# A change to a kernel

A Trainium2 kernel in raw Bass. Each change is traced through the code before it is run; then its result is given, and at the end why.

## The inputs

From the reference program:

~~~python
D_MODEL = 1024
BATCH = 1
SEQ = 128
DEPTH = 1
DEC_BATCH = 1
DEC_SEQ = 512
PAST_LEN = 128
GRID_W = 64
N_HEADS = 6
HEAD_DIM = 64
V_DIM = 2 * HEAD_DIM
ATTN_QK_WIDTH = N_HEADS * 2 * HEAD_DIM
ATTN_V_WIDTH = N_HEADS * V_DIM
N_FOURIER_GROUPS = 4
FOURIER_GROUP_DIM = 64
FOURIER_WIDTH = N_FOURIER_GROUPS * FOURIER_GROUP_DIM
IN_WIDTH = 2 * ATTN_QK_WIDTH + ATTN_V_WIDTH + FOURIER_WIDTH + 2 * D_MODEL
N_EXPERTS = 16
CAPACITY_FACTOR = 2
D_FF = 2816
ROPE_THETA = 10000.0
Q_BLOCK = 128
EPS = 1e-6
SUBLN_EPS = 1e-5
N_MOD = 6
kernel_name = 'hybrid_diffusion_diffattn_fnet_ec'
_drawn_inputs = setup_inputs
def setup_inputs(seed: int = 0) -> dict:
    key = jax.random.key(seed)
    ks = jax.random.split(key, 32)
    f32 = jnp.float32
    nrm = lambda k, shape, s: jax.random.normal(k, shape, f32) * s
    return {
        'x_prompt': nrm(ks[0], (BATCH, SEQ, D_MODEL), 1.0),
        'x_sample': nrm(ks[1], (DEC_BATCH, DEC_SEQ, D_MODEL), 1.0),
        'c': nrm(ks[2], (DEC_BATCH, D_MODEL), 1.0),
        'cache_k': nrm(ks[3], (DEC_BATCH, DEPTH, N_HEADS, PAST_LEN, 2 * HEAD_DIM), 1.0),
        'cache_v': nrm(ks[4], (DEC_BATCH, DEPTH, N_HEADS, PAST_LEN, V_DIM), 1.0),
        'c_ctx': nrm(ks[5], (D_MODEL,), 1.0),
        'w_mod': nrm(ks[6], (DEPTH, D_MODEL, N_MOD * D_MODEL), 0.5 * D_MODEL ** -0.5),
        'b_mod': nrm(ks[7], (DEPTH, N_MOD * D_MODEL), 0.02),
        'g_pre_mix': 1.0 + nrm(ks[8], (DEPTH, D_MODEL), 0.02),
        'g_post_mix': 1.0 + nrm(ks[9], (DEPTH, D_MODEL), 0.02),
        'g_pre_ffn': 1.0 + nrm(ks[10], (DEPTH, D_MODEL), 0.02),
        'g_post_ffn': 1.0 + nrm(ks[11], (DEPTH, D_MODEL), 0.02),
        'w_in': nrm(ks[12], (DEPTH, D_MODEL, IN_WIDTH), D_MODEL ** -0.5),
        'lam_q1': nrm(ks[13], (DEPTH, HEAD_DIM), 0.1),
        'lam_k1': nrm(ks[14], (DEPTH, HEAD_DIM), 0.1),
        'lam_q2': nrm(ks[15], (DEPTH, HEAD_DIM), 0.1),
        'lam_k2': nrm(ks[16], (DEPTH, HEAD_DIM), 0.1),
        'g_subln': 1.0 + nrm(ks[17], (DEPTH, V_DIM), 0.02),
        'w_proj_attn': nrm(ks[18], (DEPTH, ATTN_V_WIDTH, D_MODEL), ATTN_V_WIDTH ** -0.5),
        'w_proj_fourier': nrm(ks[19], (DEPTH, FOURIER_WIDTH, D_MODEL), FOURIER_WIDTH ** -0.5),
        'w_out': nrm(ks[20], (DEPTH, D_MODEL, D_MODEL), D_MODEL ** -0.5),
        'w_router': nrm(ks[21], (DEPTH, D_MODEL, N_EXPERTS), D_MODEL ** -0.5),
        'w_gate': nrm(ks[22], (DEPTH, N_EXPERTS, D_MODEL, D_FF), D_MODEL ** -0.5),
        'w_up': nrm(ks[23], (DEPTH, N_EXPERTS, D_MODEL, D_FF), D_MODEL ** -0.5),
        'w_down': nrm(ks[24], (DEPTH, N_EXPERTS, D_FF, D_MODEL), D_FF ** -0.5),
    }
def setup_inputs(seed=0):
    import zlib
    import numpy as np
    out = dict(_drawn_inputs(seed))
    spreads = {}
    factors = {'g_post_ffn': 8.0, 'lam_k1': 2.902, 'lam_k2': 2.874, 'g_subln': 3.295}
    for name, (base, spread) in spreads.items():
        noise = np.random.default_rng([zlib.crc32(name.encode()), seed]).standard_normal(out[name].shape)
        drawn = base * np.exp(spread * noise) if base else spread * noise
        out[name] = __import__('jax').numpy.asarray(drawn.astype(out[name].dtype))
    for name, factor in factors.items():
        out[name] = (out[name] * factor).astype(out[name].dtype)
    return out
~~~

## The kernel

This version passes the check below. Parts that the changes do not touch are left out, as marked.

~~~python
from contextlib import ExitStack
import math
import numpy as np
import concourse.bass as bass
from concourse import mybir
F32 = mybir.dt.float32
F32R = mybir.dt.float32r
U32 = mybir.dt.uint32
I32 = mybir.dt.int32
ALU = mybir.AluOpType
ACT = mybir.ActivationFunctionType
AXX = mybir.AxisListType.X
P = 128
D = 1024
KD = D // P
LAT = 512
CTX = 128
TOK = LAT + CTX
NT = TOK // P
NL = LAT // P
H = 6
DH = 64
# ... lines 23 to 29 left out
E_ = 16
# ... lines 31 to 35 left out
CL = 2 * LAT // E_
CC = 2 * CTX // E_
CT = CL + CC
NMOD = 6
NMB = 6
NB = (NMOD * D - NMB * 512) // P
NH = NB // 2
# ... lines 43 to 48 left out
CP = 96
# ... lines 50 to 52 left out
def constants():
    tok = np.arange(LAT)
    half = DH // 4
    fr = 10000.0 ** (-np.arange(half) / half)
    ang = np.stack([np.outer(tok // GRID_W, fr), np.outer(tok % GRID_W, fr)], 1)
    cos = np.repeat(np.cos(ang)[:, :, None, :], 2, 2)
    sin = np.stack([-np.sin(ang), np.sin(ang)], 2)
    rope = np.stack([cos.reshape(LAT, DH), sin.reshape(LAT, DH)], 1)
    def dft(n):
        a = 2 * np.pi * (np.outer(np.arange(n), np.arange(n)) % n) / n
        return np.cos(a), np.sin(a)
    def seq(n):
        c, s = dft(n)
        return np.stack([c, s], 1) / math.sqrt(n * FD)
    c, s = dft(FD)
    chan = np.concatenate([np.kron(np.eye(2), c), np.kron(np.eye(2), -s)], 1)
# ... lines 69 to 76 stand in the diff
        return np.asarray(v, dtype=np.float32).reshape(-1, P).T
    parts = [np.eye(P, dtype=np.float32)]
    parts += [col(i[n]) for n in ("b_mod", "g_pre_mix", "g_post_mix", "g_pre_ffn", "g_post_ffn", "c", "c_ctx", "g_subln")]
    return np.concatenate(parts, 1)
def lam_rows(i):
    lam = np.concatenate([np.asarray(i[n])[0] for n in ("lam_q1", "lam_k1", "lam_q2", "lam_k2")])
    return np.tile(lam, (P, 1))
def router_blocks(w_router):
    return np.asarray(w_router)[0].reshape(KD, P, E_).transpose(1, 0, 2).reshape(P, KD * E_)
# ... lines 86 to 117 left out
def modulation_rows(w_mod):
    rows = np.asarray(w_mod)[0][:, NMB * 512:].T.reshape(NH, 2, P, D).transpose(0, 2, 1, 3)
    return np.ascontiguousarray(rows).reshape(NH, P, 2 * D)
def condition_rows(i):
    rows = np.concatenate([np.asarray(i["c"]).reshape(-1), np.asarray(i["c_ctx"]).reshape(-1)])
    return np.tile(rows, (P, 1))
def program(nc, a, o):
# ... lines 125 to 127 left out
    with ExitStack() as ctx:
        def at(name, off, shape, dt=F32):
            return nc.alloc_sbuf_tensor_at(name, shape, dt, offset=SB0 + off)
        def sem(name):
            return ctx.enter_context(nc.semaphore(name))
        ps = ctx.enter_context(nc.psum_tensor("ps", [P, 8, 512], F32))
        xn_dram = nc.dram_tensor("xn_dram", [4 * TOK, 256], F32)
        ysum_dram = nc.dram_tensor("ysum_dram", [TOK, D], F32)
        x1_dram = nc.dram_tensor("x1_dram", [2 * TOK, 512], F32)
        gg_dram = nc.dram_tensor("gg_dram", [2 * KD, P], F32)
        RING = 135168
# ... lines 139 to 145 left out
        x1 = at("x1", RING, [P, NT, D])
# ... lines 147 to 217 left out
        xe = at("xe", E0, [P, 3, 256])
        xs = at("xs", E0 + 47104, [P, 3, 256])
        fG = at("fG", E0 + 11264, [E_, 3, 4, 32])
        yrA, yrB = at("yrA", E0 + 4096, [P, 512]), at("yrB", E0 + 6144, [P, 512])
        xeT = at("xeT", E0 + 8192, [P, KD, CP])
# ... lines 223 to 235 left out
        idx_r, idxR = at("idx_r", E0 + 52032, [CT, 1], I32), at("idxR", E0 + 52064, [CT, E_], I32)
        idx_sB = [at(f"idx_sB{n}", E0 + 51936 + 32 * n, [CC, 1], I32) for n in range(2)]
# ... lines 238 to 250 stand in the diff
            off = S0[0]
            S0[0] += (int(np.prod(shape[1:])) * 4 + 31) // 32 * 32
            return at(name, off, shape, dt)
        par = small("par", [P, 225])
        ident, pT = par[:, 0:P], par[:, P:P + 97]
        w_r = small("w_r", [P, KD, E_])
        modT = small("modT", [P, NMOD * KD, 2])
        A1, A2 = small("A1", [P, 2, KD]), small("A2", [P, 2, KD])
        GG1, GG2 = small("GG1", [P, 2, KD]), small("GG2", [P, 2, KD])
        mhalf, one = small("mhalf", [P, 1]), small("one", [P, 1])
# ... lines 261 to 263 left out
        ss2, rs2 = small("ss2", [P, NT]), small("rs2", [P, NT])
# ... lines 265 to 268 left out
        idxT = small("idxT", [P, 3, E_], I32)
        idx_g = [small(f"idx_g{g}", [P, 1], I32) for g in range(3)]
        assert SB0 + S0[0] <= 229344, S0[0]
        G_PRE_MIX, G_POST_MIX, G_PRE_FFN, G_POST_FFN, C_COL = 48, 56, 64, 72, 80
        SH1, SC1, GT1, SH2, SC2, GT2 = (KD * i for i in range(NMOD))
# ... lines 274 to 305 left out
        y_done, y_used, x1_ready, x1_sq, x1_T = (
            sem(n) for n in ("y_done", "y_used", "x1_ready", "x1_sq", "x1_T"))
        h2_a, h2_v, lg_done, lneg_ready, lexp_ready, aff_ready, affT_done, affT_used = (
            sem(n) for n in ("h2_a", "h2_v", "lg_done", "lneg_ready", "lexp_ready", "aff_ready", "affT_done", "affT_used"))
        x2_stored = [sem(f"x2_stored{i}") for i in range(2)]
# ... lines 311 to 315 left out
        yb_low, yb_high = sem("yb_low"), sem("yb_high")
        w_ld = [sem(f"w_ld{i}") for i in range(RS)]
# ... lines 318 to 326 stand in the diff
        f_sq, f_ready, out_stored, prompt_stored = (sem(n) for n in ("f_sq", "f_ready", "out_stored", "prompt_stored"))
        ctx_summed, ld_f, ld_half = sem("ctx_summed"), sem("ld_f"), sem("ld_half")
# ... lines 329 to 335 left out
        x_mul, x_add = sem("x_mul"), sem("x_add")
        N_M1 = 4
        ROUND = [0, 2, 1, 3] + list(range(4, NMB))
        INP = [FW] + 6 * [HALF]
# ... lines 340 to 347 stand in the diff
            return slab[i] if i < 3 else slab_x if i == 3 else slab_y
        UNITS = [("f", 0, c, t) for t in (0, NL) for c in range(2)]
# ... lines 350 to 358 left out
        QK = [u for u, x in enumerate(UNITS) if x[0] in "qk"]
# ... lines 360 to 428 left out
        def home(t):
            return t if t == NL else NL - 1 - t
# ... lines 431 to 437 left out
        def val(e, per, c):
            return e[0] * per + (e[1] * per + c)
# ... lines 440 to 463 left out
        def weights(x):
# ... lines 465 to 467 left out
            m, half = pair_of[x]
# ... lines 469 to 497 left out
        def _(sp):
            sp.dma_start(par[:, :], a["small"]).then_inc(ld_par, 16)
            for t in TILES:
                src = a["x_prompt"][0] if t == NL else a["x_sample"][0, t * P:(t + 1) * P]
                sp.dma_start(x1[:, home(t), :], src).then_inc(ld_x[t], 16)
# ... lines 503 to 578 left out
            for t in LATE:
                src = a["x_prompt"][0] if t == NL else a["x_sample"][0, t * P:(t + 1) * P]
                sp.dma_start(x1[:, home(t), :], src).then_inc(ld_x[t], 16)
# ... lines 582 to 588 left out
            for n, pair in enumerate(PAIR_W):
                kind, e, G, k = pair[0]
                if n == 2:
                    sp.wait_ge(mg_ev, KD)
                    sp.dma_start(order[:, :], a["order"]).then_inc(ld_order, 16)
# ... lines 594 to 605 stand in the diff
                if n == 4 * PAIRS:
                    sp.wait_ge(gg_stored, 16)
                    rows = gg_dram[0:KD, :].rearrange("(o k) p -> o (k p)", o=1)
                    sp.dma_start(gg_l[:, :], rows.to_broadcast([P, D])).then_inc(gg_loaded, 16)
# ... lines 610 to 618 left out
                if n == RS - 1:
                    sp.wait_ge(y_used, NT)
# ... lines 621 to 633 left out
        def _(pool):
# ... lines 635 to 661 left out
            for g in range(NG):
                pool.wait_ge(o_mean, g + 1)
                n = len(GROUPS[g])
                link(pool.tensor_scalar(o_rs[:, g, 0:n], o_rs[:, g, 0:n], 1.0 / (2 * DH), SUB_EPS, ALU.mult, ALU.add))
                pool.tensor_tensor(o_rs[:, g, 0:n], o_rs[:, g, 0:n], mhalf[:, :].to_broadcast([P, n]),
                                   ALU.pow).then_inc(o_rstd, 1)
            def gather(g, done):
                rows = xn_dram[0:4 * LAT, :] if g < 2 else xn_dram[:, :]
                pool.indirect_dma_start(xe[:, g, :], None, rows,
                                        bass.IndirectOffsetOnAxis(ap=idx_g[g][:, :], axis=0)).then_inc(done, 16)
            def residual_stored(t):
# ... lines 673 to 678 stand in the diff
                rstd(rs2[:, i:i + 1], ss2[:, i:i + 1], D, EPS).then_inc(row_rs, 1)
                pool.wait_ge(xq_ready, i + 1)
                dst = xn_dram[4 * t * P:4 * (t + 1) * P, :].rearrange("(p x) d -> p (x d)", x=4)
                pool.dma_start(dst, xq[i % 2][:, :]).then_inc(x2_stored[i % 2], 16)
# ... lines 683 to 690 stand in the diff
            def scatter():
                pool.indirect_dma_start(ysum_dram[:, :], bass.IndirectOffsetOnAxis(ap=idx_r[:, :], axis=0), yr[0:CT, :], None,
                                        compute_op=ALU.add).then_inc(scattered, 16)
# ... lines 694 to 700 stand in the diff
            first_rows(1)
            pool.wait_ge(tab_set, 1)
            pool.wait_ge(gg_set, 1)
            pool.dma_start(gg_dram[:, :], ggT[:, :]).then_inc(gg_stored, 16)
            with pool.Fori(0, E_ - 2) as e:
                pool.wait_ge(xs_ready, e + 2)
# ... lines 707 to 713 stand in the diff
                pool.wait_ge(scattered, e * 16 + NT * 16)
                pool.sem_inc(pool_turn, 1)
# ... lines 716 to 769 left out
        def _(pe):
            def mm(out, lhsT, rhs, first, last, **kw):
                return pe.matmul(out, lhsT, rhs, start=first, stop=last, **kw)
# ... lines 773 to 949 left out
            def gate_piece(n):
                m, j, x, k = PIECES[n]
                half, s = 6 * m + 2 * j + x, 2 * m + j
# ... lines 953 to 1016 left out
            def out_proj(i, s0, s1):
                t = LATE[i]
                if s0 == 0:
                    if i == 0:
                        pe.wait_ge(gg_ev, 4)
                        pe.wait_ge(mg_ev, KD - 1)
                    if i >= 2:
                        pe.wait_ge(y_used, i if t == NL else i - 1)
                for s in range(s0, s1):
                    n, k = divmod(s, KD)
                    if i == 0 and n == 0:
                        pe.wait_ge(m_lo, k + 1)
                        pe.wait_ge(wo_lo_ready, k + 1)
                    out = ps[:, y_bank(i) + n, :]
                    hi, lo = mT_hi[:, t, k, :], mT_lo[:, k, t * P:(t + 1) * P]
                    mm(out, hi, wo_hi[:, k, n * 512:(n + 1) * 512], k == 0, False)
                    mm(out, lo, wo_hi[:, k, n * 512:(n + 1) * 512], False, False)
                    last = mm(out, hi, wo_lo[:, k, n * 512:(n + 1) * 512], False, k == KD - 1)
                if s1 == 2 * KD:
                    last.then_inc(y_done, 1)
# ... lines 1037 to 1045 left out
            def router(i):
                pe.wait_ge(h2_a, i + 1)
                pe.wait_ge(h2_v, i + 1)
                if i >= 1:
                    pe.wait_ge(lneg_ready, i)
                for k in range(KD):
                    last = mm(ps[:, 6, 0:E_], h2T[i % 2][:, k, :], w_g[:, cond(LATE[i]), k, :], k == 0, k == KD - 1)
                last.then_inc(lg_done, 1)
            def aff_T(i):
# ... lines 1055 to 1059 left out
                pe.transpose(dst, aff[i % 2][:, :], ident).then_inc(affT_done, 1)
            out_proj(0, 0, 16)
            out_proj(1, 0, 8)
            x1_T_(0)
            pe.wait_ge(wr_ready, 1)
            mm(ps[:, 6, 64:64 + 2 * E_], one[:, :].to_broadcast([P, P]),
               s_part[:, :, :].rearrange("p c e -> p (c e)"), True, True).then_inc(shift_done, 1)
            out_proj(1, 8, 16)
            out_proj(2, 0, 8)
            x1_T_(1)
            out_proj(2, 8, 10)
            router(0)
            out_proj(2, 10, 16)
            out_proj(3, 0, 8)
# ... lines 1074 to 1098 stand in the diff
            x1_T_(3)
            a0_rows(0)
            a0_rows(1)
            out_proj(4, 0, 2)
            aff_T(1)
            a0_rows(2)
            router(3)
            out_proj(4, 2, 5)
# ... lines 1107 to 1117 stand in the diff
            def tables_T():
                pe.transpose(ps[0:2 * KD, 4, 256:256 + P], GG2[:, :, :].rearrange("p c k -> p (c k)"), ident)
# ... lines 1120 to 1129 left out
            def gate_up(e, G):
                n = 2 * GW[G]
                for k in range(KD):
                    if k == 0 and G == 0:
                        pe.wait_ge(x_add, val(e, 2, 3))
                    if k == 0 and G == 2:
                        pe.wait_ge(hid_ready, val(e, NGRP, 1))
                    elif k == 0 and not is_first(e):
                        pe.wait_ge(hid_ready, val(e, NGRP, 0 if G == 0 else -1))
# ... lines 1139 to 1144 left out
            def down(e, G):
                pe.wait_ge(hidT_ready, val(e, NGRP, G + 1))
                if G == 0 and not is_first(e):
                    pe.wait_ge(yr_ready, val(e, 2, 0))
# ... lines 1149 to 1174 left out
            def first_part(G, ks, groups):
                n = 2 * GW[G]
                for k in ks:
                    w = arrived(("gu", 0, G, k))
                    for g in groups:
                        for x in range(4):
                            last = mm(ps[32 * x:32 * x + 32, group_bank(G) + g, 0:n], xeT[:, k, 32 * g:32 * g + 32],
                                      w[:, x * n:(x + 1) * n], k == 0, k == KD - 1)
                    if 2 in groups:
                        last.then_inc(w_used, 1)
            def context_rows():
                pe.wait_ge(tab_ready, 1)
                rows_T(3, 2).then_inc(tabT_done, 1)
# ... lines 1188 to 1214 stand in the diff
                    first_gate_up()
                else:
# ... lines 1217 to 1225 left out
        def _(act):
# ... lines 1227 to 1230 left out
            for t in TILES:
                act.wait_ge(ld_x[t], 16)
                act.activation(xn[:, t, :], x1[:, home(t), :], ACT.Square, accum_out=ssx[:, t:t + 1]).then_inc(row_sq, 1)
            def mod_copy(i):
# ... lines 1235 to 1238 left out
                act.activation(mrow[:, :], ps[:, 6 + i % 2, :], ACT.Copy).then_inc(mrow_ready, 1)
            def x_raw(k):
                act.wait_ge(xT_lat, k + 1)
                act.activation(hT[:, k, 0:LAT], ps[:, k % 4, :], ACT.Copy).then_inc(h_odd, 1)
# ... lines 1243 to 1248 left out
            for b in range(2):
                act.wait_ge(xT_ctx, b + 1)
                act.activation(hT[:, 4 * b:4 * b + 4, LAT:TOK], ps[:, b, :].rearrange("p (k t) -> p k t", k=4),
                               ACT.Copy).then_inc(h_odd, 1)
            def modulated(k, c, c0, c1):
                return act.activation(hT[:, k, c0:c1], hT[:, k, c0:c1], ACT.Identity, bias=modT[:, SH1 + k, c:c + 1],
                                      scale=A1[:, c, k:k + 1])
# ... lines 1256 to 1265 left out
            def in_high(n, piece):
# ... lines 1267 to 1272 left out
                act.activation(in_hi[n % 2][:, k:k + 2, :], in_slab[n % 2][:, k:k + 2, :], ACT.Copy).then_inc(high_ready, 1)
            def fourier_out(u):
                c0, c1 = (0, LAT) if u < 2 else (LAT, TOK)
                act.wait_ge(z_done, u + 1)
                act.activation(fT[:, u % 2, c0:c1], ps[:, bank(u), 0:c1 - c0], ACT.Copy).then_inc(z_act, 1)
            act.wait_ge(h_even, 9)
            act.wait_ge(h_odd, 11)
            for t in range(NT):
# ... lines 1281 to 1286 left out
                act.activation(hT_hi[:, :, t * P:(t + 1) * P], hT[:, :, t * P:(t + 1) * P], ACT.Copy).then_inc(hh_ready, 1)
# ... lines 1288 to 1295 left out
            def t_copy(j):
                act.wait_ge(t_done, j + 1)
                b = ps[:, 4 + j % 2, 0:HALF].rearrange("p (h t) -> p h t", h=3)
                kind, _, half, t = UNITS[QK[j]]
                h0 = 3 * half
                if kind == "q":
                    act.activation(qT[:, h0:h0 + 3, t * P:(t + 1) * P], b, ACT.Copy, scale=DH ** -0.5).then_inc(t_ev, 1)
                else:
                    act.activation(kT[:, h0:h0 + 3, P + t * P:2 * P + t * P], b, ACT.Copy).then_inc(t_ev, 1)
# ... lines 1305 to 1382 left out
            def half_tanh(n):
# ... lines 1384 to 1391 left out
                act.activation(buf[:, x * HT:(x + 1) * HT], ps[:, 5 + n % 3, 0:HT], ACT.Tanh, scale=0.5).then_inc(sig_done, 1)
# ... lines 1393 to 1413 left out
            for h in range(H):
                act.activation(oT_hi[:, h, :], oT[:, h, :], ACT.Copy).then_inc(high_ready, 1)
# ... lines 1416 to 1418 left out
            def scale_rows():
# ... lines 1420 to 1422 left out
                for b in range(4):
                    act.activation(ggrow[:, b // 2, (b % 2) * 512:(b % 2 + 1) * 512], ps[:, 4 + b, :],
                                   ACT.Copy).then_inc(gg_ev, 1)
            def merged_high(m):
                act.wait_ge(mg_ev, m + 1)
                act.wait_ge(gate_done, 6 * KD)
                act.activation(mT_hi[:, :, m, :], mT[:, m, :].rearrange("p (t c) -> p t c", c=P), ACT.Copy).then_inc(m_hi, 1)
            def out_high(k):
                act.wait_ge(ld_wo, 16)
                act.activation(wo_hi[:, k, :], wo_sb[:, k, :], ACT.Copy).then_inc(wo_hi_ready, 1)
# ... lines 1433 to 1441 left out
            def y_square(i):
                act.wait_ge(y_done, i + 1)
# ... lines 1444 to 1450 left out
            def quarters(i):
                act.wait_ge(row_rs, residual_rs(i))
                if i >= 2:
                    act.wait_ge(x2_stored[i % 2], 16 * (i // 2))
                dst = xq[i % 2][:, :].rearrange("p (x f c) -> p f x c", x=4, f=KD)
                src = x1[:, home(LATE[i]), :].rearrange("p (f x c) -> p f x c", f=KD, x=4)
                act.activation(dst, src, ACT.Copy, scale=rs2[:, i:i + 1]).then_inc(xq_ready, 1)
            def h2_high(i):
# ... lines 1459 to 1461 left out
                act.activation(h2T[i % 2][:, 4:KD, :], ps[:, 5, :].rearrange("p (k t) -> p k t", k=4), ACT.Copy).then_inc(h2_a, 1)
            def l_exp(i):
                act.wait_ge(lneg_ready, i + 1)
                if i >= 2:
                    act.wait_ge(affT_done, i - 1)
                    act.wait_ge(a0_ready, i - 1)
# ... lines 1468 to 1478 left out
            x1_square(3)
            l_exp(2)
# ... lines 1481 to 1495 stand in the diff
            quarters(4)
            l_exp(4)
            def silu(e, G):
                act.wait_ge(w_used, used_up("gu", e, G))
                if G > 0 or not is_first(e):
                    act.wait_ge(hid_ready, val(e, NGRP, G))
                b = group_bank(G)
                act.activation(sil[:, :, 0:GW[G]], ps[:, b:b + 3, 0:GW[G]], ACT.Silu).then_inc(sil_ready, 1)
            def result_out(e):
                act.wait_ge(w_used, used_up("d", e, 2))
                act.wait_ge(scattered, val(e, 16, 16 * NT))
                for n in range(2):
                    last = act.activation(yr[0:CL, 512 * n:512 * n + 512], ps[CL * n:CL * n + CL, 3, :], ACT.Copy,
                                          scale=gA[CL * n:CL * n + CL, bass.ds(number(e), 1)])
                last.then_inc(yr_ready, 1)
                for n in range(2):
                    last = act.activation(yr[CL:CT, 512 * n:512 * n + 512], ps[32 * n:32 * n + CC, 4, :], ACT.Copy,
                                          scale=gB[32 * n:32 * n + CC, bass.ds(number(e), 1)])
# ... lines 1514 to 1540 left out
            rows = gg_dram[KD:2 * KD, :].rearrange("(o k) p -> o (k p)", o=1)
            act.dma_start(gg_c[:, :], rows.to_broadcast([P, D])).then_inc(gg_loaded, 16)
# ... lines 1543 to 1549 left out
            act.activation(yb[0:64, :], ps[64:128, 4, :], ACT.Copy).then_inc(yb_low, 1)
# ... lines 1551 to 1555 left out
            act.activation(f_dump[:, 0:512], yrA[:, :], ACT.Square, scale=D ** -0.5, accum_out=ssz[:, 0:1]).then_inc(f_sq, 1)
        @block.vector
        def _(dve):
# ... lines 1559 to 1563 left out
            for t in TILES:
                dve.wait_ge(row_rs, TILES.index(t) + 1)
                dve.tensor_scalar(xn[:, t, :], x1[:, home(t), :], rsx[:, t:t + 1], None, ALU.mult).then_inc(xn_ready, 1)
# ... lines 1567 to 1571 left out
            def mod_sum(i):
# ... lines 1573 to 1575 left out
                dve.tensor_reduce(modT[:, m:m + 4, :], parts[:, :, 0:2, :], AXX, ALU.add).then_inc(mod_summed, 1)
# ... lines 1577 to 1639 left out
            def rotate(j, u):
                kind, n, half, t = UNITS[u]
# ... lines 1642 to 1794 left out
            for m in range(KD):
# ... lines 1796 to 1804 left out
                dve.tensor_tensor(mT[:, m, :], mT[:, m, :], t_pa[:, :], ALU.add).then_inc(mg_ev, 1)
# ... lines 1806 to 1825 left out
            def residual(i):
# ... lines 1827 to 1832 left out
                dve.scalar_tensor_tensor(row[i % 2][:, :], ps[:, b:b + 2, :].rearrange("p b n -> p (b n)"),
                                         rsy[:, i:i + 1], ggrow[:, cond(t), :], ALU.mult, ALU.mult).then_inc(y_used, 1)
                dve.wait_ge(y_used, i + 1)
                dve.tensor_tensor(x1[:, home(t), :], x1[:, home(t), :], row[i % 2][:, :], ALU.add).then_inc(x1_ready, 1)
# ... lines 1837 to 1841 left out
            def l_max(i):
# ... lines 1843 to 1846 left out
                dve.tensor_reduce(lneg[:, i:i + 1], lg[i % 2][:, :], AXX, ALU.max, negate=True).then_inc(lneg_ready, 1)
            def affinity(i):
# ... lines 1849 to 1852 left out
                if i < NL:
                    dve.wait_ge(aff_ready, i + 1)
                    dve.tensor_copy(a0[:, i:i + 1], aff[i % 2][:, 0:1]).then_inc(a0_ready, 1)
            def choose(work, n, c0, r, more):
                v8, i8 = topv[:, c0 + 8 * r:c0 + 8 * r + 8], topi[:, c0 + 8 * r:c0 + 8 * r + 8]
                link(dve.max(v8, work[:, 0:n]))
                link(dve.max_index(i8, v8, work[:, 0:n]))
                if more:
                    link(dve.match_replace(work[:, 0:n], v8, work[:, 0:n], -1.0))
# ... lines 1862 to 1873 left out
            def compare(t, n0, n1, slot, op, within=None):
# ... lines 1875 to 1880 left out
                else:
                    done = dve.scalar_tensor_tensor(out, there, a0[:, t:t + 1], within, op, ALU.mult,
                                                    accum_out=counts5[:, t, slot:slot + 1])
# ... lines 1884 to 1889 left out
            link(dve.memset(counts5[:, :, :], 0.0))
            dve.wait_ge(ld_order, 16)
            dve.wait_ge(a0_spread, 2)
            compare(0, 0, 2, 0, ALU.is_gt)
            compare(0, 0, 1, 3, ALU.is_equal, earlier)
# ... lines 1895 to 1900 stand in the diff
            compare(1, 2, 3, 1, ALU.is_gt)
            compare(2, 0, 2, 4, ALU.is_ge)
            compare(2, 2, 3, 1, ALU.is_gt)
            compare(2, 2, 3, 3, ALU.is_equal, earlier)
            affinity(3)
            dve.wait_ge(a0_spread, 4)
            for t in range(NL):
                compare(t, 3, 4, 2, ALU.is_gt)
            compare(3, 0, 2, 4, ALU.is_ge)
            compare(3, 2, 3, 0, ALU.is_ge)
# ... lines 1911 to 1923 stand in the diff
                dve.tensor_tensor(dst, src, gain_, ALU.mult).then_inc(x_mul, 1)
            def shifted(c, g0, g1):
# ... lines 1926 to 1954 stand in the diff
            link(dve.tensor_copy(work_c[:, :], ps[0:E_, 7, P:2 * P]))
            for r in range(CC // 8):
                choose(work_c, CTX, CL, r, r < CC // 8 - 1)
            for x in range(4):
                for n in range(2):
                    last = dve.tensor_scalar(fG[:, 2, x, CC * n:CC * (n + 1)], topi[:, CL:CT], 4.0, float(4 * LAT + x),
                                             ALU.mult, ALU.add)
            link(last)
            dve.sem_inc(tab_ready, 1)
# ... lines 1964 to 1970 stand in the diff
                    last = dve.tensor_scalar(fG[:, g, x, :], topi[:, 32 * g:32 * g + 32], 4.0, float(x), ALU.mult, ALU.add)
# ... lines 1972 to 1979 stand in the diff
            for n in range(2):
                dve.tensor_scalar(fA[:, n * CL:(n + 1) * CL], topf[:, 0:CL], 2.0, float(n), ALU.mult, ALU.add)
                dve.tensor_scalar(fB[:, n, :], topf[:, CL:CT], 2.0, float(n), ALU.mult, ALU.add)
                dve.tensor_copy(vA[:, n * CL:(n + 1) * CL], topv[:, 0:CL])
            for n in range(4):
                last = dve.tensor_copy(vB[:, 32 * n:32 * n + CC], topv[:, CL:CT])
# ... lines 1986 to 1990 left out
            for n in range(2):
                dve.tensor_scalar(idx_oB[n][:, :], ps[0:CC, 4, (5 + n) * E_ - 1:(5 + n) * E_], -2.0 * LAT, None, ALU.add)
            dve.tensor_copy(ggT[:, :], ps[0:2 * KD, 4, 256:256 + P]).then_inc(gg_set, 1)
            dve.tensor_copy(gA[:, :], ps[:, 4, 2 * E_:3 * E_])
            dve.tensor_copy(idxR[:, :], ps[0:CT, 4, 6 * E_:7 * E_])
# ... lines 1996 to 2009 stand in the diff
                dve.wait_ge(sil_ready, val(e, NGRP, G + 1))
                if G > 0 or not is_first(e):
                    dve.wait_ge(hidT_ready, val(e, NGRP, G))
                n, b = GW[G], group_bank(G)
                dve.tensor_tensor(hid[:, :, 0:n], sil[:, :, 0:n], ps[:, b:b + 3, n:2 * n], ALU.mult).then_inc(hid_ready, 1)
            def turned(e, G):
                dve.wait_ge(hid_ready, val(e, NGRP, G + 1))
                dve.transpose(hidT[G][:, :, :], hid[:, :, 0:GW[G]]).then_inc(hidT_ready, 1)
            def result_sum(e):
                dve.wait_ge(w_used, used_up("d", e, 2))
                dve.tensor_copy(yb[CL:CT, :], ps[CL + 32:CT + 32, 4, :]).then_inc(yb_high, 1)
                dve.wait_ge(yb_high, val(e, 1, 1))
                dve.wait_ge(yb_low, val(e, 1, 1))
                scale = gB[CL:CT, bass.ds(number(e), 1)]
                dve.scalar_tensor_tensor(yr[CL:CT, 0:512], ps[CL:CT, 4, :], scale, yr[CL:CT, 0:512], ALU.mult, ALU.add)
                dve.scalar_tensor_tensor(yr[CL:CT, 512:D], yb[CL:CT, :], scale, yr[CL:CT, 512:D],
                                         ALU.mult, ALU.add).then_inc(yr_ready, 1)
# ... lines 2027 to 2041 left out
            def finish(i):
# ... lines 2043 to 2047 left out
                dve.tensor_tensor(fin[t][:, :], fin[t][:, :], x1[:, home(t), :], ALU.add).then_inc(f_ready, 1)
# ... lines 2049 to 2070 left out
            def both_halves(i, n, m):
# ... lines 2072 to 2074 left out
                dve.scalar_tensor_tensor(rsz[0:2 * m, n:n + 1], ssz[0:2 * m, n:n + 1], EPS, ssw[0:2 * m, n:n + 1],
                                         ALU.add, ALU.add).then_inc(z_sum, 1)
            def finished(i, n, p, z, zg, zx):
                dve.wait_ge(f_rs, NT + i + 1)
                dve.scalar_tensor_tensor(z[0:p, :], zg[0:p, :], rsz[0:p, n:n + 1], zx[0:p, :], ALU.mult,
                                         ALU.add).then_inc(f_ready, 1)
            dve.wait_ge(ctx_summed, 1)
            dve.scalar_tensor_tensor(yrB[0:64, :], ps[0:64, 4, :], gB[0:64, e:e + 1], zfB[:, :], ALU.mult,
                                     ALU.add).then_inc(z_ready, 1)
            dve.wait_ge(z_ready, 1)
            dve.wait_ge(yb_low, E_)
            dve.scalar_tensor_tensor(yrB[0:64, :], yb[0:64, :], gB[0:64, e:e + 1], yrB[0:64, :], ALU.mult, ALU.add).then_inc(z_ready, 1)
# ... lines 2087 to 2091 left out
            dve.scalar_tensor_tensor(yrA[:, :], ps[:, 3, :], gA[:, e:e + 1], zfA[:, :], ALU.mult, ALU.add).then_inc(z_ready, 1)
# ... lines 2093 to 2129 left out
~~~

## The check

Each version is built for the chip and then run in the instruction-level simulator with its race detector on. The run must end, and the outputs must be finite and agree with the reference within bounds. A version can fail by a data race, a semaphore race, a deadlock, NaN or inf, wrong values, a read of memory that it has not written, or a refusal by the build. The simulator fills memory that was never written with NaN and refuses most reads of bytes that still belong to an earlier tile. The race detector takes semaphore waits and drains, with what follows from them, as order. Queue order serves between TensorE's matmuls and transposes, except in the row-tile case below; on another engine it does not order a compute instruction's write after an earlier compute instruction's read, whatever the distance. It also counts as data races, when nothing orders them, two engines on one PSUM bank and 32-partition quadrant, reads included; two matmuls from different row tiles of one tiling mode into one bank and quadrant; and two Pool instructions in which different Q7 cores both read or both write the same 16 partitions, the cores being counted from each operand's start partition. A wait on an engine's compute instruction covers its earlier compute instructions. Most reads of SBUF or PSUM bytes last written under another tensor's name are refused, padding included.

## Change 1, to the kernel above

~~~diff
--- before.py
+++ after.py
@@ -69,8 +69,11 @@
     rope = rope.reshape(NL, P, 2 * DH).transpose(1, 0, 2)
     long = seq(LAT)
     half = np.concatenate([long[:, 0, 0:HC], long[:, 1, 0:HS]], 1).reshape(NL, P, HC + HS).transpose(1, 0, 2)
-    earlier = np.arange(P)[None, :] < np.arange(P)[:, None]
-    order = np.concatenate([np.tile(np.arange(CL), (P, 1)), earlier], 1)
+    p = np.arange(P)
+    earlier = p[None, :] < p[:, None]
+    rows = np.stack([np.stack([4 * p, np.full(P, 4 * P * t)], 1) for t in range(NL)] + [np.tile([1, 0], (P, 1))], 1)
+    quarter = np.where(p[:, None] == 0, p[None, :] // 32, 0)
+    order = np.concatenate([np.tile(np.arange(CL), (P, 1)), earlier, rows.reshape(P, -1), quarter], 1)
     return {"rope": rope, "dftl": half, "dftc": seq(CTX), "chan": chan, "order": order}
 def small_columns(i):
     def col(v):
@@ -238,13 +241,15 @@
         work = at("work", 131072, [E_, LAT])
         topv = at("topv", 133120, [E_, CT])
         topi = at("topi", 133440, [E_, CT], U32)
-        order = at("order", 106496, [P, CL + P])
+        NR = 2 * (NL + 1)
+        order = at("order", 106496, [P, CL + P + NR + P])
         places, earlier = order[:, 0:CL], order[:, CL:CL + P]
-        a0, rank = at("a0", 107264, [P, NL]), at("rank", 107296, [P, NL])
-        counts5 = at("counts5", 107328, [P, NL, 5])
-        onehot = at("onehot", 107424, [P, NL, CL])
-        chosen = at("chosen", 108448, [P, 512])
-        compared = at("compared", 108448, [P, 20 * P], mybir.dt.bfloat16)
+        a0, rank = at("a0", 107840, [P, NL]), at("rank", 107872, [P, NL])
+        counts5 = at("counts5", 107904, [P, NL, 5])
+        onehot = at("onehot", 108000, [P, NL, CL], mybir.dt.bfloat16)
+        row_numbers = at("row_numbers", 108512, [P, NR + P], mybir.dt.bfloat16)
+        compared = at("compared", 108800, [P, 20 * P], mybir.dt.bfloat16)
+        xs_first = at("xs_first", 108800, [P, 2, 256])
         topf = at("topf", E0 + 49792, [E_, CT])
         S0 = [E0 + 53248]
         def small(name, shape, dt=F32):
@@ -318,9 +323,9 @@
         w_last_ld = [sem(f"w_last_ld{i}") for i in range(len(LAST_AT))]
         idxg_set, idxs_set, gathered, scattered = (
             sem(n) for n in ("idxg_set", "idxs_set", "gathered", "scattered"))
-        ld_order, a0_ready, a0_spread, counted, onehot_ready = (
-            sem(n) for n in ("ld_order", "a0_ready", "a0_spread", "counted", "onehot_ready"))
-        first_chosen, chosen_copied, first_T = sem("first_chosen"), sem("chosen_copied"), sem("first_T")
+        first_gathered, first_turned = sem("first_gathered"), sem("first_turned")
+        ld_order, a0_ready, a0_spread, counted, onehot_ready, first_places = (
+            sem(n) for n in ("ld_order", "a0_ready", "a0_spread", "counted", "onehot_ready", "first_places"))
         pool_turn = sem("pool_turn")
         xs_ready, sil_ready, hid_ready, yr_ready = (
             sem(n) for n in ("xs_ready", "sil_ready", "hid_ready", "yr_ready"))
@@ -340,8 +345,8 @@
         N_SPLIT = 4 * 6
         FLOW = [("mod", i) for i in range(N_M1)]
         FLOW += [("in", 0), ("in", 1), ("mod", 4), ("half", 0), ("half", 1), ("in", 2), ("mod", 5), ("in", 3), ("half", 2),
-                 ("half", 3), ("in", 4), ("half", 4), ("half", 5), ("in", 5), ("half", 6), ("in", 6)]
-        FLOW += [("half", h) for h in range(7, NH)]
+                 ("half", 3), ("in", 4), ("half", 4), ("half", 5), ("in", 5), ("half", 6), ("half", 7), ("in", 6)]
+        FLOW += [("half", h) for h in range(8, NH)]
         def slab_of(kind, i):
             if kind == "in":
                 return f_slab if i == 0 else in_slab[i % 2]
@@ -594,12 +599,13 @@
                     sp.wait_ge(y_done, 4)
                 if n == 3:
                     sp.wait_ge(y_done, NT)
+                    sp.wait_ge(first_gathered, 32)
                 if n == 6:
                     sp.wait_ge(x2_stored[1], 16 * (NT // 2))
                     sp.wait_ge(x1_sq, NL)
                     sp.wait_ge(lg_done, NL)
                 if n == RS - 1:
-                    sp.wait_ge(first_T, 1)
+                    sp.wait_ge(x_add, 2)
                     sp.wait_ge(x1_sq, NT)
                     sp.wait_ge(x2_stored[0], 16 * ((NT + 1) // 2))
                     sp.wait_ge(lexp_ready, NT)
@@ -673,6 +679,12 @@
                 dst = x1_dram[2 * t * P:2 * (t + 1) * P, :].rearrange("(p n) d -> p (n d)", n=2)
                 pool.dma_start(dst, x1[:, home(t), :]).then_inc(x1_stored, 16)
             for i, t in enumerate(LATE):
+                if t == NL:
+                    for x in range(2):
+                        pool.wait_ge(x2_stored[x], 32)
+                    pool.wait_ge(idxg_set, 2)
+                    gather(0, first_gathered)
+                    gather(1, first_gathered)
                 pool.wait_ge(row_sq, NT + i + 1)
                 rstd(rsy[:, i:i + 1], ssy[:, i:i + 1], D, EPS).then_inc(row_rs, 1)
                 pool.wait_ge(x1_sq, i + 1)
@@ -683,8 +695,7 @@
                 if t < NL:
                     residual_stored(t)
             pool.wait_ge(x2_stored[0], 16 * ((NT + 1) // 2))
-            pool.wait_ge(x2_stored[1], 16 * (NT // 2))
-            pool.wait_ge(idxg_set, 1)
+            pool.wait_ge(idxg_set, 3)
             gather(2, gathered)
             residual_stored(NL)
             pool.wait_ge(tab_set, 1)
@@ -694,7 +705,7 @@
             def first_rows(e):
                 for g in range(3):
                     pool.tensor_copy(idx_g[g][:, :], idxT[:, g, e:e + 1]).then_inc(idxg_set, 1)
-                pool.wait_ge(idxg_set, 3 * e + 1)
+                pool.wait_ge(idxg_set, 3 * e + 3)
                 for g in range(3):
                     gather(g, gathered)
             pool.wait_ge(xs_ready, 1)
@@ -707,7 +718,7 @@
                 pool.sem_inc(pool_turn, 1)
                 for g in range(3):
                     pool.tensor_copy(idx_g[g][:, :], idxT[:, g, bass.ds(e + 2, 1)]).then_inc(idxg_set, 1)
-                pool.wait_ge(idxg_set, e * 3 + 7)
+                pool.wait_ge(idxg_set, e * 3 + 9)
                 pool.sem_inc(pool_turn, 1)
                 for g in range(3):
                     gather(g, gathered)
@@ -1074,25 +1085,21 @@
             x1_T_(2)
             out_proj(3, 8, 16)
             def a0_rows(t):
+                if t == 0:
+                    pe.wait_ge(y_used, NL)
                 if t == 3:
                     pe.wait_ge(h2_a, NL)
-                if t == 0:
-                    pe.wait_ge(y_used, NL)
                 pe.wait_ge(a0_ready, t + 1)
                 pe.transpose(a0_row(t), a0[:, t:t + 1].to_broadcast([P, P]), ident).then_inc(a0_spread, 1)
-            def choose_first():
+            def first_rows_of():
                 pe.wait_ge(onehot_ready, 1)
-                for t in range(NL):
-                    for x in range(4):
-                        half, g = divmod(x, 2)
-                        last = mm(ps[32 * x:32 * x + 32, 1, :], onehot[:, t, 32 * g:32 * g + 32],
-                                  x1[:, home(t), 512 * half:512 * half + 512], t == 0, t == NL - 1)
-                last.then_inc(first_chosen, 1)
-            def first_turn():
-                pe.wait_ge(chosen_copied, 1)
-                for c in range(4):
-                    last = pe.transpose(ps[:, 2 - c // 2 * 2, c % 2 * P:(c % 2 + 1) * P], chosen[:, c * P:(c + 1) * P], ident)
-                last.then_inc(first_T, 1)
+                for g in range(2):
+                    out = ps[:, 1, 2 * g:2 * g + 2]
+                    for t in range(NL):
+                        chosen = onehot[:, t, 32 * g:32 * g + 32].unsqueeze(1).to_broadcast([P, 4, 32])
+                        mm(out, chosen, row_numbers[:, 2 * t:2 * t + 2], t == 0, False)
+                    last = mm(out, row_numbers[:, NR:NR + P], row_numbers[:, 2 * NL:NR], False, True)
+                last.then_inc(first_places, 1)
             router(1)
             aff_T(0)
             router(2)
@@ -1107,11 +1114,9 @@
             aff_T(2)
             a0_rows(3)
             aff_T(3)
-            out_proj(4, 5, 8)
-            choose_first()
-            out_proj(4, 8, 11)
-            first_turn()
-            out_proj(4, 11, 16)
+            out_proj(4, 5, 10)
+            first_rows_of()
+            out_proj(4, 10, 16)
             def rows_T(bank_, g):
                 return pe.transpose(ps[:, bank_, g * E_:(g + 1) * E_], fG[:, g, :, :].rearrange("e x j -> e (x j)"),
                                     par[0:E_, 0:E_])
@@ -1188,27 +1193,29 @@
             def latent_rows():
                 pe.wait_ge(tab_ready, 2)
                 for g in range(2):
-                    last = rows_T(7, g)
+                    last = rows_T(3, g)
                 last.then_inc(tabT_done, 1)
             def first_gate_up():
+                pe.wait_ge(x_add, 1)
+                first_part(0, range(2), (0,))
                 pe.wait_ge(x_add, 2)
-                first_part(0, range(3), (0, 1))
+                first_part(0, range(2), (1,))
                 x1_T_(NT - 1)
+                first_part(0, range(2, 3), (0, 1))
+                router(NT - 1)
                 first_part(0, range(3, 4), (0, 1))
-                router(NT - 1)
-                first_part(0, range(4, 5), (0, 1))
                 aff_T(NT - 1)
-                first_part(0, range(5, 7), (0, 1))
+                first_part(0, range(4, 6), (0, 1))
                 context_rows()
-                first_part(0, range(7, KD), (0, 1))
-                first_part(1, range(3), (0, 1))
-                latent_rows()
-                first_part(1, range(3, 4), (0, 1))
+                first_part(0, range(6, KD), (0, 1))
+                first_part(1, range(5), (0, 1))
                 pe.wait_ge(x_add, 3)
                 first_part(0, range(KD), (2,))
+                for k in range(KD):
+                    first_part(1, (k,), (2,) if k < 5 else (0, 1, 2))
+                    if k == 4:
+                        latent_rows()
                 tables_T()
-                for k in range(KD):
-                    first_part(1, (k,), (2,) if k < 4 else (0, 1, 2))
                 pe.wait_ge(tab_set, 1)
             def multiply_expert(e):
                 if is_first(e):
@@ -1481,15 +1488,6 @@
             h2_high(3)
             quarters(3)
             l_exp(3)
-            act.wait_ge(first_chosen, 1)
-            act.activation(chosen[:, :], ps[:, 1, :], ACT.Copy).then_inc(chosen_copied, 1)
-            act.wait_ge(first_T, 1)
-            for c in range(2):
-                for half in range(2):
-                    k, n = 4 * half + 2 + c, c * P + CL * half
-                    last = act.activation(xeT[:, k, 0:CL], ps[:, 0, n:n + CL], ACT.Identity,
-                                          bias=modT[:, SH2 + k, 0:1], scale=A2[:, 0, k:k + 1])
-            last.then_inc(x_add, 1)
             y_square(4)
             x1_square(4)
             h2_high(4)
@@ -1895,6 +1893,7 @@
             compare(1, 0, 1, 4, ALU.is_ge)
             compare(1, 1, 2, 0, ALU.is_gt)
             compare(1, 1, 2, 3, ALU.is_equal, earlier)
+            dve.tensor_copy(row_numbers[:, :], order[:, CL + P:CL + P + NR + P])
             l_max(3)
             dve.wait_ge(a0_spread, 3)
             compare(0, 2, 3, 1, ALU.is_gt)
@@ -1911,13 +1910,15 @@
             link(compare(3, 3, 4, 3, ALU.is_equal, earlier))
             dve.tensor_reduce(rank[:, :], counts5[:, :, :], AXX, ALU.add).then_inc(counted, 1)
             dve.wait_ge(counted, 1)
-            for t in range(NL):
-                last = dve.tensor_scalar(onehot[:, t, :], places, rank[:, t:t + 1], rs2[:, t:t + 1], ALU.is_equal, ALU.mult)
-            last.then_inc(onehot_ready, 1)
+            dve.tensor_tensor(onehot[:, :, :], places.unsqueeze(1).to_broadcast([P, NL, CL]),
+                              rank[:, :].unsqueeze(2).to_broadcast([P, NL, CL]), ALU.is_equal).then_inc(onehot_ready, 1)
+            dve.wait_ge(first_places, 1)
+            for g in range(2):
+                dve.tensor_reduce(idx_g[g][:, :], ps[:, 1, 2 * g:2 * g + 2], AXX, ALU.add).then_inc(idxg_set, 1)
             dve.wait_ge(affT_done, NL)
             dve.tensor_copy(work[:, :], ps[0:E_, 7, :]).then_inc(affT_used, 1)
             dve.wait_ge(affT_used, 1)
-            def scaled(c, g0, g1):
+            def scaled(c, g0, g1, xs=xs):
                 src = xs[:, g0:g1, :].rearrange("p g (f j) -> p f g j", f=KD)
                 dst = xeT[:, :, 32 * g0:32 * g1].rearrange("p f (g j) -> p f g j", j=32)
                 gain_ = A2[:, c, :].unsqueeze(2).unsqueeze(3).to_broadcast([P, KD, g1 - g0, 32])
@@ -1926,29 +1927,28 @@
                 dst = xeT[:, :, 32 * g0:32 * g1]
                 shift = modT[:, SH2:SH2 + KD, c:c + 1].to_broadcast([P, KD, 32 * (g1 - g0)])
                 dve.tensor_tensor(dst, dst, shift, ALU.add).then_inc(x_add, 1)
-            def first_latents():
-                dve.wait_ge(first_T, 1)
-                for c in range(2):
-                    for half in range(2):
-                        k, n = 4 * half + c, c * P + CL * half
-                        last = dve.tensor_scalar(xeT[:, k, 0:CL], ps[:, 2, n:n + CL], A2[:, 0, k:k + 1],
-                                                 modT[:, SH2 + k, 0:1], ALU.mult, ALU.add)
-                last.then_inc(x_add, 1)
+            def first_latents(g):
+                dve.wait_ge(first_gathered, 32 if g else 16)
+                dve.transpose(xs_first[:, g, :], xe[:, g, :]).then_inc(first_turned, 1)
+                dve.wait_ge(first_turned, g + 1)
+                if g == 0:
+                    dve.wait_ge(y_done, NT)
+                scaled(0, g, g + 1, xs_first)
+                dve.wait_ge(x_mul, g + 1)
+                shifted(0, g, g + 1)
             def first_context():
                 dve.wait_ge(gathered, 16)
                 dve.transpose(xs[:, 2, :], xe[:, 2, :]).then_inc(xs_ready, 1)
                 dve.wait_ge(xs_ready, 1)
                 scaled(1, 2, 3)
-                dve.wait_ge(x_mul, 1)
+                dve.wait_ge(x_mul, 3)
                 shifted(1, 2, 3)
-            for r in range(3):
-                choose(work, LAT, 0, r, True)
-            first_latents()
-            for r in range(3, 5):
-                choose(work, LAT, 0, r, True)
+            choose(work, LAT, 0, 0, True)
+            for g in range(2):
+                first_latents(g)
             residual(NT - 1)
             h2_low(NT - 1)
-            choose(work, LAT, 0, 5, True)
+            choose(work, LAT, 0, 1, True)
             l_max(NT - 1)
             affinity(NT - 1)
             dve.wait_ge(affT_done, NT)
@@ -1964,7 +1964,10 @@
             dve.wait_ge(tabT_done, 1)
             dve.tensor_copy(idx_g[2][:, :], ps[:, 3, 2 * E_:2 * E_ + 1]).then_inc(idxg_set, 1)
             dve.tensor_copy(idxT[:, 2, :], ps[:, 3, 2 * E_:3 * E_])
-            for r in range(6, CL // 8):
+            for r in range(2, 5):
+                choose(work, LAT, 0, r, True)
+            first_context()
+            for r in range(5, CL // 8):
                 choose(work, LAT, 0, r, r < CL // 8 - 1)
             for g in range(2):
                 for x in range(4):
@@ -1972,8 +1975,7 @@
             link(last)
             dve.sem_inc(tab_ready, 1)
             dve.wait_ge(tabT_done, 2)
-            dve.tensor_copy(idxT[:, 0:2, :], ps[:, 7, 0:2 * E_].rearrange("p (g e) -> p g e", g=2))
-            first_context()
+            dve.tensor_copy(idxT[:, 0:2, :], ps[:, 3, 0:2 * E_].rearrange("p (g e) -> p g e", g=2))
             dve.tensor_copy(topf[:, 0:CL], topi[:, 0:CL])
             link(dve.tensor_scalar(topf[:, CL:CT], topi[:, CL:CT], float(LAT), None, ALU.add))
             link(dve.memset(vB[:, :], 0.0))
@@ -1996,14 +1998,14 @@
             dve.tensor_copy(gB[:, :], ps[:, 4, 3 * E_:4 * E_]).then_inc(tab_set, 1)
             def tokens_scaled(e):
                 dve.wait_ge(gathered, val(e, 48, 16))
-                dve.wait_ge(x_mul, val(e, 2, -1))
+                dve.wait_ge(x_mul, val(e, 2, 1))
                 dve.transpose(xs[:, :, :].rearrange("p g d -> p (g d)"), xe[:, :, :].rearrange("p g d -> p (g d)")).then_inc(
                     xs_ready, 1)
                 dve.wait_ge(xs_ready, val(e, 1, 1))
                 scaled(0, 0, 2)
                 scaled(1, 2, 3)
             def tokens_shifted(e):
-                dve.wait_ge(x_mul, val(e, 2, 1))
+                dve.wait_ge(x_mul, val(e, 2, 3))
                 shifted(0, 0, 2)
                 shifted(1, 2, 3)
             def gated(e, G):
~~~

### Trace

1. The hunks in order.
 - Host: `order` gains 5 pairs `rows` and the 128-wide `quarter`.
 - SBUF: `order` widens; `a0`, `rank`, `counts5` and `compared` move; `onehot` becomes bf16; `row_numbers` and `xs_first` are new; `chosen` goes.
 - Semaphores: `first_gathered`, `first_turned` and `first_places` are added; three `first_*`/`chosen_*` ones go.
 - `FLOW`: half 7 moves ahead of `("in", 6)`.
 - SP: waits on `first_gathered` 32 and `x_add` 2.
 - Pool: two gathers for expert 0 before tile `NL`; `idxg_set` targets rise by 2.
 - PE: `first_rows_of` in bank 1; `latent_rows` in bank 3; the first gate/up is reordered.
 - ACT: the first `xeT` half goes.
 - DVE: `row_numbers` copy, new `onehot`, index reduces, `first_latents(g)`, reordered `choose` calls, `x_mul` targets up by 2.

2. Bytes of the moved buffers. `order` holds 64+128+10+128 = 330 floats, 1320 bytes, 106496 to 107816; `a0` begins at 107840. `counts5` takes 80 bytes, 107904 to 107984. `onehot` is 4*64*2 = 512, 108000 to 108512. `row_numbers` is 138*2 = 276, ending at 108788. `compared` is 5120, 108800 to 113920, 352 bytes further than before. The next tenant is not printed. `xs_first` takes 2048 over `compared`; DVE writes it whole by transpose before reading it, after `counted` has covered the compares.

3. Are the row numbers right? `rhs` for t is [4p, 512t]. With the one-hot as stationary operand, output partition 32x+j receives 4p and 512t of the token of rank 32g+j. The last matmul has a stationary operand nonzero only in row 0, value m//32, against [1, 0], so it adds x. The sum is 4*(128t+p)+x. The values 508, 1536 and 3 are exact in bf16, and PSUM sums in fp32. `xn_dram` stores row `4*token + x`, so the numbers match.

4. Is the data layout right? `quarters` writes xq as (x, f, c), scaled by `rs2`; a gathered row holds f*32+c for quarter x. The 32x32 block transpose places channel c of quarter x on partition 32x+c, column 32f+j. `scaled` reads exactly `(f j)` and multiplies by `A2`. Dropping `rs2` from `onehot` is matched by the stored scaling.

5. Are the gathered rows stored first? Pool at `t == NL` (i = 4) waits `x2_stored[x]` 32 for both x. Stores 0 and 2 give 32 on one, 1 and 3 give 32 on the other, and store 4 is issued later. The gathers therefore see completed rows.

6. Index semaphore. DVE reduces into `idx_g[0]` and `idx_g[1]`: `idxg_set` 2, matching Pool's wait. The context copy makes 3, matching `pool.wait_ge(idxg_set, 3)`. `first_rows(1)` makes 6 and waits 3*1+3 = 6. In the loop e=0 makes 9 and waits 9; e=13 makes 48 and waits 48. Those counts agree. The reduce reads two fp32 PSUM values and writes int32; the Trainium skill does not say how the builder treats an int32 sum, so nothing is concluded there.

7. Now the completion of the gathers. Pool runs `gather(0, first_gathered)` and `gather(1, first_gathered)` with nothing between. Each ends in `.then_inc(done, 16)`. DVE for g=0 runs `dve.wait_ge(first_gathered, 32 if g else 16)`, then `dve.transpose(xs_first[:, g, :], xe[:, g, :])`. Does 16 mean that gather 0 has landed? Both gathers are in flight together, as gather 1 is not gated on gather 0. The Trainium skill's DMA page says the increment is made of contributions from 16 engines finishing independently, that nothing orders DMAs across those engines, and that two DMAs in flight on one semaphore can satisfy a wait meant for the first. A count of 16 can be 10 from gather 0 and 6 from gather 1. Issue on the same Pool queue is not completion order, so `xe[:, 0, :]` may be read while part of it is still being written. No other DVE wait stands between: `y_done` comes after the transpose and speaks of PE only. The wait at 16 can be met by different increments.

8. Is this the habit of the surrounding code? `tokens_scaled` waits `val(e, 48, 16)`, which is 64 for e=1: all 16 from the first context gather and all 48 of the new three. `first_context` waits 16 on `gathered` when only gather 2 has been issued. `x2_stored` is split by parity, and store i+2 needs `xq` refilled after a wait for store i. Those printed waits cover every increment issued so far; the new 16 is a partial wait.

9. Remaining counters. `x_mul`: two from `first_latents`, third in `first_context` (waits 3); e=1 waits 3, then 5 after two more. `x_add`: 1, 2, 3; `gate_up` e=1 waits 5. Both agree. Reuse of `idx_g` and `xe` by `first_rows(1)` follows `xs_ready` 1, which DVE gives after waiting `first_gathered` 32 and `first_turned` 2.

10. Could it hang? DVE in `first_latents(0)` needs Pool's gathers, which need `idxg_set` 2 from DVE earlier and stored tiles 0 to 3. `y_done` NT needs PE's `out_proj(4, 10, 16)`, after `first_rows_of`, which needs `onehot_ready`, given before. `first_context` needs `gathered` 16, after `idxg_set` 3, set earlier by DVE. No cycle appears. The slab flow for the moved half lies in omitted lines.

11. PSUM. Bank 1 is written by PE, reduced by DVE after `first_places`, and rewritten by group 1 after `x_add` 2, later on DVE. Bank 3 columns 0 to 32 are written after `tab_ready` 2, which follows DVE's read of columns 32 to 48. Both orders hold. The printed lines do not give `group_bank` or `y_bank`.

12. Removed waits. `first_T` at `n == RS - 1` is replaced by `x_add` 2, after DVE's reads of `xs_first` and the one-hot. `x2_stored[1]` 32 is still waited on earlier by Pool. The ACT block's waits guarded only buffers that are gone.

13. Weighing. The arithmetic, layout and counters hold. The fault is the intermediate wait for 16 on `first_gathered` while two unordered gathers raise it. It is structural on every schedule, since both gathers are issued back to back. The semaphore ambiguity comes at the wait itself, ahead of the unordered read of `xe[:, 0, :]` that it permits. The forecast is a semaphore race; a data race report on `xe` is the second possibility.

Verdict before the run: it fails with a semaphore race (chance of passing: 14 in 100).

### Result

The version was refused by the build.

~~~text
AssertionError: matmul: the stationary operand (lhsT) lowers to [[256, 128], [0, 4], [1, 32]], which must be a [K, M] pattern with exactly one free dimension (got 3 dims including the partition dim); slice or rearrange lhsT so its free dims merge (the compiler back end: "RHS AP can only have one free dimension")
  line 780, in program: @block.tensor
  line 1118, in _: first_rows_of()
  line 1100, in first_rows_of: mm(out, chosen, row_numbers[:, 2 * t:2 * t + 2], t == 0, False)
  line 783, in mm: return pe.matmul(out, lhsT, rhs, start=first, stop=last, **kw)
~~~

## Trying a fix

The message refuses the `lhsT` of `mm(out, chosen, ...)`: it lowers to [[256, 128], [0, 4], [1, 32]], while a stationary operand may have one free dimension. The 256 is NL * CL, the onehot row. Here `chosen` is 32 columns that `unsqueeze(1).to_broadcast([P, 4, 32])`, added by the change, repeats four times; steps 0 and 1 cannot merge. The repair must put the same 32 columns on all four output quadrants through single-dimension operands. One matmul per quadrant, as in the removed `choose_first`, does so without SBUF space for a replicated onehot. Each quadrant takes its 32 columns of the quarter block, closing its own group. No other printed stationary operand repeats a block this way. Step 7's partial wait at 16, a separate fault of the change, becomes 32 too.

~~~diff
--- before.py
+++ after.py
@@ -1095,9 +1095,9 @@
                 pe.wait_ge(onehot_ready, 1)
                 for g in range(2):
-                    out = ps[:, 1, 2 * g:2 * g + 2]
-                    for t in range(NL):
-                        chosen = onehot[:, t, 32 * g:32 * g + 32].unsqueeze(1).to_broadcast([P, 4, 32])
-                        mm(out, chosen, row_numbers[:, 2 * t:2 * t + 2], t == 0, False)
-                    last = mm(out, row_numbers[:, NR:NR + P], row_numbers[:, 2 * NL:NR], False, True)
+                    for x in range(4):
+                        out = ps[32 * x:32 * x + 32, 1, 2 * g:2 * g + 2]
+                        for t in range(NL):
+                            mm(out, onehot[:, t, 32 * g:32 * g + 32], row_numbers[:, 2 * t:2 * t + 2], t == 0, False)
+                        last = mm(out, row_numbers[:, NR + 32 * x:NR + 32 * x + 32], row_numbers[:, 2 * NL:NR], False, True)
                 last.then_inc(first_places, 1)
             router(1)
@@ -1929,5 +1929,5 @@
                 dve.tensor_tensor(dst, dst, shift, ALU.add).then_inc(x_add, 1)
             def first_latents(g):
-                dve.wait_ge(first_gathered, 32 if g else 16)
+                dve.wait_ge(first_gathered, 32)
                 dve.transpose(xs_first[:, g, :], xe[:, g, :]).then_inc(first_turned, 1)
                 dve.wait_ge(first_turned, g + 1)
~~~

Every stationary operand is now 32 adjacent columns. Each quadrant's first matmul clears only its own bits, and group 0 is complete there before group 1 starts. Counts are unchanged: one `first_places` increment follows all 40 matmuls. The wait at 32 covers both gathers and adds no cycle, since Pool issues them together. Left open are the int32 output of the index reduce, the tenant after `compared`, and slab order in omitted lines. Chance of passing: 66 in 100.

The patched version was refused by the build.

~~~text
ValueError: Not accumulating in float32! This might be a precision bug. Fix or silence `with nc.allow_low_precision(reason=...):`
  line 2129, in kernel: program(nc, aps, outs)
  line 1555, in program: @block.vector
  line 1917, in _: dve.tensor_reduce(idx_g[g][:, :], ps[:, 1, 2 * g:2 * g + 2], AXX, ALU.add).then_inc(idxg_set, 1)
~~~

### A second try, on top of the first

The run shows the first fault gone: the matmuls now build, and the refusal has moved to a second one that it hid. The message names `dve.tensor_reduce(idx_g[g][:, :], ps[:, 1, 2 * g:2 * g + 2], AXX, ALU.add)`, brought in by the change. Its output `idx_g[g]` is I32, and the builder wants an adding reduce to end in float32; step 6 left this open. The repair here sums in F32 and converts by a plain copy, as the printed `idx_g[2]` copy does. The check is not silenced here. `rank` can hold the sums: its reader, the onehot compare, precedes `onehot_ready`, which PE awaits before `first_places`. `link` orders the copies after the reduce. The other printed adding reduces write F32 tensors, as far as their declarations are printed.

~~~diff
--- before.py
+++ after.py
@@ -1914,6 +1914,7 @@
                               rank[:, :].unsqueeze(2).to_broadcast([P, NL, CL]), ALU.is_equal).then_inc(onehot_ready, 1)
             dve.wait_ge(first_places, 1)
+            link(dve.tensor_reduce(rank[:, 0:2], ps[:, 1, 0:4].rearrange("p (g n) -> p g n", n=2), AXX, ALU.add))
             for g in range(2):
-                dve.tensor_reduce(idx_g[g][:, :], ps[:, 1, 2 * g:2 * g + 2], AXX, ALU.add).then_inc(idxg_set, 1)
+                dve.tensor_copy(idx_g[g][:, :], rank[:, g:g + 1]).then_inc(idxg_set, 1)
             dve.wait_ge(affT_done, NL)
             dve.tensor_copy(work[:, :], ps[0:E_, 7, :]).then_inc(affT_used, 1)
~~~

The reduce now writes F32 and reads four adjacent PSUM columns as two pairs. The sums reach at most 2047, exact in fp32 and in the int32 copy. `idxg_set` still rises by 2, so Pool's counts hold. `link` is left out of the print but likely waits for its instruction, as the `choose` chain needs. Hidden still are races or overlaps of the moved buffers and slab order, which no run has yet reached. Chance of passing: 66 in 100.

The patched version passed the check.

The last run passed, so the two build refusals are cured for the check; the patched version was not run on a chip. Both halves of the sum survive, the conversion moving into a copy. That `link` waits is inferred from its printed uses. The tenant after `compared` and the slab order lie in left-out lines, so for them only the passing run speaks. The wait at 32 gives up the overlap of the first transpose with gather 1. No run tested that wait alone, so the race at 16 is not proven.

## Why change 1 failed

Two build rules decide, both shown by the messages. A stationary operand has one free dimension: a repeat over a run of 32 columns would merge with it only if the outer step were 32, and a step of 0 is not. Before the change, `choose_first` met this rule with a plain slice of `onehot` for each block of 32 output partitions.

The second rule is that the builder refuses an adding `tensor_reduce` that does not accumulate in float32, unless the code stands under `nc.allow_low_precision(reason=...)`. It is a guard on precision: no run showed a wrong index, and sums of at most 2047 are small enough to be exact. The int32 output of the index reduce broke it, and the first refusal hid this because PE's block is built before DVE's. Before the change no such reduce was there: the first expert's rows came from the one-hot matmul, without row numbers. The context index is made by `tensor_copy`, which converts without adding.

The wait at 16 on `first_gathered` is a separate matter. An increment of gather 1 is ordered neither after that wait nor after gather 0's increments, so it could race; no run had the wait at 16 in a version that built.

On a chip. The build refuses this version, so no program exists and nothing reaches a chip.

The trace in hindsight. Step 3 went wrong. It took the one-hot as stationary operand and worked out only the values; the shape after `.unsqueeze(1).to_broadcast([P, 4, 32])` was never written as steps and counts. Two cues were printed: the removed `choose_first` used four matmuls on plain slices, and the broadcasts kept as `lhsT`, such as `one[:, :].to_broadcast([P, P])`, have one free dimension.

Step 6 saw the int32 output of the adding reduce and concluded nothing. The second run shows that it is refused. The printed cue was the neighbour `idx_g[2]`, filled by a plain copy; `rank`, the other reduce in that stretch, is F32.

Step 7's reasoning about the shared `first_gathered` agrees with the Trainium skill's DMA page. Step 13 ranked that race ahead of build rules that come before any wait.

Step 12 has two slips that did not decide the result. The one-hot is read by PE's matmuls, not by DVE; `x_add` 2 covers those reads because DVE waits for `first_places` first. The removed ACT block's wait for `first_T` guarded its reads of PSUM bank 0, which is still there; what is gone is the reads.

To carry over. When a change feeds a matmul's `lhsT` through `unsqueeze` or `to_broadcast`, write out its [step, count] pairs and check that everything after the partition pair merges into one free dimension; a step-0 repeat outside a step-1 run does not. Check the output dtype of each new adding `tensor_reduce` as well: sum in float32 and convert with a copy, or, where the lower precision is known to be harmless, allow it with a stated reason.
